# A change to a kernel

A Trainium2 kernel in raw Bass. Each change is traced through the code before it is run; then its result is given, and at the end why.

## The inputs

From the reference program:

~~~python
D_MODEL = 1024
BATCH = 1
SEQ = 256
DEPTH = 2
CHUNK = 64
Q_BLOCK = 128
PLE_DIM = 256
ROPE_THETA = 10000.0
EPS = 1e-6
MLA_HEADS = 8
MLA_NOPE_DIM = 64
MLA_ROPE_DIM = 32
MLA_QK_DIM = MLA_NOPE_DIM + MLA_ROPE_DIM
MLA_V_DIM = 64
MLA_Q_RANK = 256
MLA_KV_RANK = 128
DIFF_HEADS = 4
DIFF_HEAD_DIM = 64
DIFF_V_DIM = 2 * DIFF_HEAD_DIM
MIX_WIDTH = MLA_HEADS * MLA_V_DIM + DIFF_HEADS * DIFF_V_DIM
IN_SPLITS = (MLA_Q_RANK, MLA_KV_RANK, MLA_ROPE_DIM,
             DIFF_HEADS * 2 * DIFF_HEAD_DIM, DIFF_HEADS * 2 * DIFF_HEAD_DIM,
             DIFF_HEADS * DIFF_V_DIM)
IN_WIDTH = sum(IN_SPLITS)
N_GROUPS = 4
EXPERTS_PER_GROUP = 8
TOP_K_IN_GROUP = 2
EXPERT_FF = 256
kernel_name = "hymba_mla_diffattn_hier_moe_ple"
_drawn_inputs = setup_inputs
def setup_inputs(seed: int = 0) -> dict:
    key = jax.random.key(seed)
    ks = iter(jax.random.split(key, 40))
    f32 = jnp.float32
    def nrm(shape, scale):
        return jax.random.normal(next(ks), shape, f32) * scale
    def gain(shape):
        return 1.0 + 0.02 * jax.random.normal(next(ks), shape, f32)
    L, D = DEPTH, D_MODEL
    x = nrm((BATCH, SEQ, D), 1.0)
    p = nrm((DEPTH, BATCH, SEQ, PLE_DIM), 1.0)
    offset = jax.random.randint(next(ks), (BATCH, 1), 0, 64, dtype=jnp.int32) * CHUNK
    positions = (offset + jnp.arange(SEQ, dtype=jnp.int32)[None, :]).astype(jnp.int32)
    G, EP, F = N_GROUPS, EXPERTS_PER_GROUP, EXPERT_FF
    return {
        "x": x,
        "p": p,
        "positions": positions,
        "attn_norm": gain((L, D)),
        "w_in": nrm((L, D, IN_WIDTH), D ** -0.5),
        "q_a_norm": gain((L, MLA_Q_RANK)),
        "w_uq": nrm((L, MLA_Q_RANK, MLA_HEADS * MLA_QK_DIM), MLA_Q_RANK ** -0.5),
        "kv_a_norm": gain((L, MLA_KV_RANK)),
        "w_ukv": nrm((L, MLA_KV_RANK, MLA_HEADS * (MLA_NOPE_DIM + MLA_V_DIM)), MLA_KV_RANK ** -0.5),
        "mla_q_norm": gain((L, MLA_QK_DIM)),
        "mla_k_norm": gain((L, MLA_QK_DIM)),
        "diff_q_norm": gain((L, DIFF_HEAD_DIM)),
        "diff_k_norm": gain((L, DIFF_HEAD_DIM)),
        "lambda_q1": nrm((L, DIFF_HEAD_DIM), 0.1),
        "lambda_k1": nrm((L, DIFF_HEAD_DIM), 0.1),
        "lambda_q2": nrm((L, DIFF_HEAD_DIM), 0.1),
        "lambda_k2": nrm((L, DIFF_HEAD_DIM), 0.1),
        "diff_subln": gain((L, DIFF_V_DIM)),
        "w_out": nrm((L, MIX_WIDTH, D), MIX_WIDTH ** -0.5),
        "ffn_norm": gain((L, D)),
        "w_group": nrm((L, D, G), D ** -0.5),
        "b_group": nrm((L, G), 0.01),
        "w_router": nrm((L, D, G * EP), D ** -0.5),
        "b_router": nrm((L, G * EP), 0.01),
        "w_gate": nrm((L, G, EP, D, F), D ** -0.5),
        "w_up": nrm((L, G, EP, D, F), D ** -0.5),
        "w_down": nrm((L, G, EP, F, D), F ** -0.5),
        "ple_norm": gain((L, D)),
        "w_ple_gate": nrm((L, D, D), D ** -0.5),
        "w_ple_proj": nrm((L, PLE_DIM, D), PLE_DIM ** -0.5),
    }
def setup_inputs(seed=0):
    import zlib
    import numpy as np
    out = dict(_drawn_inputs(seed))
    spreads = {}
    factors = {'q_a_norm': 5.594,
     'kv_a_norm': 3.321,
     'mla_q_norm': 3.603,
     'mla_k_norm': 5.144,
     'b_group': 4.369,
     'b_router': 3.794,
     'ple_norm': 8.0}
    for name, (base, spread) in spreads.items():
        noise = np.random.default_rng([zlib.crc32(name.encode()), seed]).standard_normal(out[name].shape)
        drawn = base * np.exp(spread * noise) if base else spread * noise
        out[name] = __import__('jax').numpy.asarray(drawn.astype(out[name].dtype))
    for name, factor in factors.items():
        out[name] = (out[name] * factor).astype(out[name].dtype)
    return out
~~~

## The kernel

This version passes the check below. Parts that the changes do not touch are left out, as marked.

~~~python
import math
from contextlib import ExitStack
# ... lines 3 to 8 stand in the diff
AX = mybir.AxisListType
ds = bass.ds
P = 128
D = 1024
SEQ = 256
DEPTH = 2
TT = SEQ // P
KD = D // P
CHUNK = 64
EPS = 1e-6
PLE = 256
MH, NOPE, ROPE, MV = 8, 64, 32, 64
MQK = NOPE + ROPE
QR, KVR = 256, 128
DH, DHD = 4, 64
DV = 2 * DHD
MAPS = 2 * DH
SPLITS = [(0, 416), (416, 928), (928, 1440), (1440, 1952)]
NG, NEG, FF = 4, 8, 256
NE = NG * NEG
KF = FF // P
BLK = 64
# ... lines 31 to 39 stand in the diff
C_IOTA = C_MV + CHUNK
C_FM = C_IOTA + NSLOT
# ... lines 42 to 48 stand in the diff
TWO_PI_3 = 2.0 * math.pi - TWO_PI_1 - TWO_PI_2
ROUND = 12582912.0
PI = 3.1415925
def constants():
# ... lines 53 to 61 left out
    c[:, C_IOTA:C_IOTA + NSLOT] = np.arange(NSLOT)
    c[:, C_FM:C_FM + HB] = np.float32(10000.0) ** (-np.arange(0, ROPE, 2, dtype=np.float32) / ROPE)
# ... lines 64 to 72 stand in the diff
        kinds = [("z0", 2), ("z1", 2), ("z2", 2), ("z3", 2), ("uq", 1), ("ukv", 1), ("out0", 2), ("out1", 2)]
        kinds += [(("expert", e), 3) for e in range(NE)]
# ... lines 75 to 94 stand in the diff
T_BANK = (3, 4)
O_BANK = (1, 2)
DISP_BANK = (6, 7, 0, 1, 2, 3, 6, 7)
YT_BANK = (0, 1, 2, 3, 6, 7, 0, 1)
class Stage:
    def __init__(self, sem, n):
        self.sem, self.n = sem, n
    def at(self, layer, k=None):
        return self.sem, layer * self.n + (self.n if k is None else k)
def trunk_kernel(nc, x, p, positions, attn_norm, w_in, q_a_norm, w_uq, kv_a_norm, w_ukv, mla_q_norm,
# ... lines 105 to 107 left out
    with ExitStack() as ctx:
        def sb(name, shape, dt=F32):
            return ctx.enter_context(nc.sbuf_tensor(name, shape, dt))
        def sem(name):
            return ctx.enter_context(nc.semaphore(name))
        def stage(name, n):
            return Stage(sem(name), n)
        ctx.enter_context(nc.allow_non_contiguous_dma(reason="gains with one value per partition"))
        PS = ctx.enter_context(nc.psum_tensor("PS", [P, 8, CB], F32))
        ring = sb("ring", [P, RING * SLOT])
        cst = sb("cst", [P, NCONST])
# ... lines 119 to 131 left out
        g_diff = sb("g_diff", [P, DEPTH, 2, 2, DHD])
        bias = sb("bias", [P, DEPTH, NG + NE])
        w_rt = sb("w_rt", [P, DEPTH, KD, NG + NE])
# ... lines 135 to 141 stand in the diff
        trig_m = sb("trig_m", [P, 2, TT, 2, HB])
        trig_d = sb("trig_d", [P, 2, TT, 2, HD])
# ... lines 144 to 151 left out
        ods = sb("ods", [P, TT * DH])
        odr = sb("odr", [P, TT * DH])
# ... lines 154 to 160 stand in the diff
            v = area[:, used[0]:used[0] + n]
            used[0] += n
            assert used[0] <= AREA, used[0]
            return v
# ... lines 165 to 170 left out
        rtmp = part(1024)
# ... lines 172 to 186 left out
        ocat = sb("ocat", [P, TT, D])
        ocf = ocat[:, :, :].rearrange("p t n -> p (t n)")
# ... lines 189 to 203 left out
        used[0] = 0
        mTs = part(KD * (NSLOT + BLK)).rearrange("p (k s) -> p k s", k=KD)
        yTs = part(KD * (NSLOT + BLK)).rearrange("p (k s) -> p k s", k=KD)
# ... lines 207 to 231 stand in the diff
        one = {k: sem("one_" + k) for k in ("pow", "posf", "pTc0", "lamp", "lame", "ang", "sin", "trig", "gains")}
# ... lines 233 to 284 left out
        s_ctl = stage("ctl", 1)
# ... lines 286 to 288 left out
        s_Gc = stage("Gc", 1)
        s_disp = stage("disp", KD)
# ... lines 291 to 301 stand in the diff
        s_cmb = stage("cmb", 4)
        s_pp = stage("pp", 4)
        s_gt = stage("gt", 4)
        s_sg = stage("sg", 4)
        s_fin = stage("fin", 4)
        stored = sem("stored")
# ... lines 308 to 317 stand in the diff
            if idx < 4:
                a = 2 * (idx % 2)
# ... lines 320 to 338 stand in the diff
                    src = w_in[layer].rearrange("(p k) n -> p k n", k=KD)[:, :, a:b]
                    dst = slots(item, KD, b - a)
                elif kind == "uq":
                    src = w_uq[layer].rearrange("(p k) n -> p k n", k=2)
                    dst = slots(item, 2, MH * MQK)
                elif kind == "ukv":
                    src = w_ukv[layer]
                    dst = ring[:, s * SLOT:s * SLOT + 1024]
                elif kind[:3] == "out" or kind[:4] == "gate":
                    c = int(kind[-1])
                    w = w_out if kind[:3] == "out" else w_ple_gate
                    src = w[layer].rearrange("(p k) n -> p k n", k=KD)[:, :, c * CB:(c + 1) * CB]
                    dst = slots(item, KD, CB)
                else:
# ... lines 353 to 361 stand in the diff
                        dst = ring[:, s * SLOT:(s + 1) * SLOT]
                    else:
# ... lines 364 to 384 stand in the diff
                    sp.dma_start(out[0, t * P:(t + 1) * P, c * CB:(c + 1) * CB],
                                 h[:, t, c * CB:(c + 1) * CB]).then_inc(stored, 16)
            sp.wait_ge(stored, 16 * 2 * TT)
        @block.gpsimd
        def _(pool):
            chain = [0]
            s_chain = sem_pool
            def link(ins):
                chain[0] += 1
                ins.then_inc(s_chain, 1)
                pool.wait_ge(s_chain, chain[0])
            nc.gpsimd.memset(expo[:, :], -0.5).then_inc(one["pow"], 1)
            pool.wait_ge(one["pow"], 1)
            def root(dst, src, n, wait, done):
                pool.wait_ge(*wait)
                nc.gpsimd.tensor_tensor(dst, src, expo[:, 0:n], ALU.pow).then_inc(done.sem, 1)
            for l in range(DEPTH):
                root(rstd[:, :], mstat[:, :], TT, s_ms.at(l, 1), s_rs)
                pool.wait_ge(one["trig"], 6)
                pool.wait_ge(loaded["small"], 16 * N_SMALL)
# ... lines 405 to 443 left out
                pool.wait_ge(*s_hms.at(l, 5))
# ... lines 445 to 456 stand in the diff
                act.dma_start(dst, src).then_inc(loaded["small"], 16)
            for l in range(DEPTH):
# ... lines 459 to 481 left out
            def square_tiles(l, k):
                for t in range(TT):
                    if t == 0:
                        if k == 0 and l == 0:
                            act.wait_ge(loaded["x"], 32)
# ... lines 487 to 501 left out
            for l in range(DEPTH):
# ... lines 503 to 526 left out
                for t, b in enumerate((6, 0)):
# ... lines 528 to 532 left out
                    dst = qm[:, t, :].rearrange("p (b h n) -> p b h n", b=2, h=4)[:, :, :, 0:NOPE]
                    srcn = src.rearrange("p b (h n) -> p b h n", h=4)[:, :, :, 0:NOPE]
                    act.activation(dst, srcn, ACT.Copy).then_inc(s_qn.sem, 1)
                for t, b in enumerate((2, 4)):
# ... lines 537 to 540 left out
                    dst = junk.rearrange("p (t b h n) -> p t b h n", t=2, b=2, h=4)[:, t]
# ... lines 542 to 546 left out
                for j in range(6):
                    idx = 2 * j + 1
                    act.wait_ge(*s_hT.at(l, idx + 1))
                    rows, dst, gain = hT_dest(l, idx)
# ... lines 551 to 555 left out
                for m in range(16 + 1):
                    if m < 16:
# ... lines 558 to 560 left out
                        kind, hd = (0, m) if m < MAPS else (1, m - MAPS)
# ... lines 562 to 567 left out
                    if m >= 1 and (m - 1) % 2 == 1:
# ... lines 569 to 572 left out
                        act.activation(prT[:, 1, :], PS[:, 4, 0:384], ACT.Copy).then_inc(s_Ts.sem, 1)
# ... lines 574 to 585 left out
                for k in range(1, KD, 2):
                    act.wait_ge(*s_disp.at(l, k + 1))
# ... lines 588 to 600 stand in the diff
                square_tiles(l, 2)
# ... lines 602 to 607 left out
        def _(dve):
            chain = [0]
            def link(ins):
                chain[0] += 1
                ins.then_inc(sem_dve, 1)
# ... lines 613 to 624 stand in the diff
                    for cs in range(2):
                        ins = ts(ang[:, t, cs, :], freq, posf[:, t:t + 1], None, ALU.mult)
# ... lines 627 to 639 left out
                ts(red[:, :, :, :], red[:, :, :, :], PI, -PI, ALU.min, ALU.max).then_inc(one["ang"], 1)
            def rotary_tables():
                dve.wait_ge(one["sin"], 2)
                for dst, a, n in ((trig_m, 0, HB), (trig_d, HB, HD)):
                    cos, sin = trig_raw[:, :, 0, a:a + n], trig_raw[:, :, 1, a:a + n]
                    cp(dst[:, 0], cos.unsqueeze(2).broadcast_to([P, TT, 2, n])).then_inc(one["trig"], 1)
                    ts(dst[:, 1, :, 0, :], sin, -1.0, None, ALU.mult).then_inc(one["trig"], 1)
                    cp(dst[:, 1, :, 1, :], sin).then_inc(one["trig"], 1)
            def gains():
                dve.wait_ge(loaded["small"], 16 * N_SMALL)
                for l in range(DEPTH):
# ... lines 651 to 653 left out
                    for j in range(2):
                        link(tt(lamp[:, j, :], lamv[:, l, 2 * j, :], lamv[:, l, 2 * j + 1, :], ALU.mult))
                        red_(lams[:, l, j:j + 1], lamp[:, j, :], AX.X, ALU.add).then_inc(one["lamp"], 1)
                dve.wait_ge(one["lame"], 1)
# ... lines 658 to 661 left out
            def norm(l, k):
                dve.wait_ge(*s_sq_at(l, k))
                ts(mstat[:, :], ssh[:, :], 1.0 / D, EPS, ALU.mult, ALU.add).then_inc(s_ms.sem, 1)
                dve.wait_ge(*s_rs.at(l, k + 1))
                ts(hn[:, 1, :], h[:, 1, :], rstd[:, 1:2], None, ALU.mult).then_inc(s_hn1.sem, 1)
# ... lines 667 to 672 left out
            def head_ms(w, n):
                ts(ssq[:, w], ssq[:, w], 1.0 / n, EPS, ALU.mult, ALU.add).then_inc(s_hms.sem, 1)
# ... lines 675 to 684 left out
            for l in range(DEPTH):
                norm(l, 0)
# ... lines 687 to 695 stand in the diff
                ts(lms[:, TT:2 * TT], lss[:, TT:2 * TT], 1.0 / KVR, EPS, ALU.mult, ALU.add).then_inc(s_lms.sem, 1)
                link(cp(kr, bank(4, 2)[:, :, QR + KVR:QR + KVR + ROPE]))
                link(tt(krs[:, :, :], kr, kr, ALU.mult))
                red_(sskr[:, :], krs[:, :, :], AX.X, ALU.add).then_inc(s_kr.sem, 1)
# ... lines 700 to 717 left out
                ts(ckvT, PS[:, 5, 0:SEQ], g_ckv[:, l, 0:1], None, ALU.mult).then_inc(s_lTc.sem, 1)
# ... lines 719 to 732 left out
                for t, b in enumerate((6, 0)):
# ... lines 734 to 738 left out
                    dst = qm[:, t, :].rearrange("p (b h n) -> p b h n", b=2, h=4)[:, :, :, NOPE:MQK]
# ... lines 740 to 863 left out
                tt(R["dm"], R["m2"], R["m1"], ALU.subtract).then_inc(s_ra.sem, 1)
# ... lines 865 to 877 left out
                pos = PS[:, 5, 0:TT * NE].rearrange("p (t n) -> p t n", t=TT)
                for oh, t_, s in (("oh1", "t1", "s1"), ("oh2", "t2", "s2")):
                    link(tt(R[t_], R[oh], pos, ALU.mult))
                    link(red_(R[s], R[t_], AX.X, ALU.add))
                for t in range(TT):
                    link(ts(pdis[:, t, :], iota_slot, rt["s1"][:, t, :], None, ALU.is_equal))
# ... lines 884 to 897 stand in the diff
                    to = NE + 2 * NE * ((j + 1) % 2)
# ... lines 899 to 914 stand in the diff
                tt(GT, GT, gtmp, ALU.add).then_inc(s_GT.sem, 1)
# ... lines 916 to 931 stand in the diff
                for c in range(2):
# ... lines 933 to 948 left out
                dve.sem_inc(s_h.sem, 1)
        @block.tensor
        def _(pe):
            mm = nc.tensor.matmul
            def used():
                pe.drain().then_inc(weights_used, 1)
            def tr(dst, src, rows=P):
                return pe.transpose(dst, src, ident[0:rows, 0:rows] if rows < P else ident)
# ... lines 957 to 964 left out
            def aT_ready(l, n_):
# ... lines 966 to 977 stand in the diff
                transposed_pass(l, 0, hn)
                aT_ready(l, 0)
                for c, b in enumerate((4, 6, 0, 2)):
                    item = ITEM[l, f"z{c}"]
# ... lines 982 to 989 stand in the diff
                                     stop=(k == KD - 1))
# ... lines 991 to 1000 left out
                item = ITEM[l, "uq"]
# ... lines 1002 to 1012 left out
                item = ITEM[l, "ukv"]
# ... lines 1014 to 1101 left out
                for c in range(2):
                    item = ITEM[l, f"out{c}"]
# ... lines 1104 to 1129 left out
                mm(PS[:, 5, 3 * NE:4 * NE], ones, M1, start=False, stop=True).then_inc(s_pos.sem, 1)
                pe.wait_ge(*s_P.at(l))
                for k in range(KD):
                    if k >= 6:
                        pe.wait_ge(*(s_dv if k == 6 else s_da).at(l, 1))
# ... lines 1135 to 1140 stand in the diff
                for s in range(4):
                    for t in range(TT):
# ... lines 1143 to 1183 stand in the diff
                    s, half = j // 2, j % 2
                    for d in range(4):
                        ins = tr(PS[:, YT_BANK[j], d * P:(d + 1) * P], yTs[:, half * 4 + d, s * P:(s + 1) * P])
# ... lines 1187 to 1192 stand in the diff
                            ins = mm(bank(4 + 2 * c + t), G[:, s, t * P:(t + 1) * P], ys[:, s, c * CB:(c + 1) * CB],
                                     start=(s == 0), stop=(s == 3))
# ... lines 1195 to 1198 left out
                item = ITEM[l, "proj"]
                w = slots(item, 2, D)
                arrival(pe, item)
# ... lines 1202 to 1208 stand in the diff
                aT_ready(l, 3)
# ... lines 1210 to 1224 left out
def kernel(**inputs):
# ... lines 1226 to 1231 left out
    for name in _INS:
        a = _np.ascontiguousarray(inputs[name])
        arrays[f"in_{name}"] = a
        args.append(nc.dram_tensor(f"in_{name}", a.shape, _mybir.dt.from_np(a.dtype), kind="ExternalInput").ap())
    const = constants()
    arrays["in_const"] = const
    args.append(nc.dram_tensor("in_const", const.shape, _mybir.dt.float32, kind="ExternalInput").ap())
    args.append(nc.dram_tensor("out_0", (1, SEQ, D), _mybir.dt.float32, kind="ExternalOutput").ap())
# ... lines 1240 to 1242 left out
~~~

## The check

Each version is built for the chip and then run in the instruction-level simulator with its race detector on. The run must end, and the outputs must be finite and agree with the reference within bounds. A version can fail by a data race, a semaphore race, a deadlock, NaN or inf, wrong values, a read of memory that it has not written, or a refusal by the build. The simulator fills memory that was never written with NaN and refuses most reads of bytes that still belong to an earlier tile.

## Change 1, to the kernel above

~~~diff
--- before.py
+++ after.py
@@ -3,6 +3,7 @@
 import concourse.bass as bass
 from concourse import mybir
 F32 = mybir.dt.float32
+F32R = mybir.dt.float32r
 I32 = mybir.dt.int32
 ALU = mybir.AluOpType
 ACT = mybir.ActivationFunctionType
@@ -31,9 +32,14 @@
 NSLOT = 2 * SEQ
 CB = 512
 SLOT = 2048
-EPI = 4
-RING = 3 * EPI
-EXPERT_ITERS = NE // EPI
+REGIONS = 3
+RING = 3 * REGIONS
+CHUNKS = 6
+CH = 3 * SLOT // CHUNKS
+NBUF = 3
+POOL_CHUNKS = (2, 5)
+DVE_CHUNKS = tuple(c for c in range(CHUNKS) if c not in POOL_CHUNKS)
+MAXBLK = NE + NSLOT // BLK
 HB = ROPE // 2
 HD = DHD // 2
 C_ID, C_TRI, C_ONE, C_MU, C_MV = 0, 128, 256, 384, 512
@@ -42,7 +48,10 @@
 C_FD = C_FM + HB
 C_E32 = C_FD + HD
 C_G4 = C_E32 + NE
-NCONST = C_G4 + NG
+C_MOD = C_G4 + NG
+C_J = C_MOD + NE
+C_II = C_J + 1
+NCONST = C_II + P
 INV_2PI = 1.0 / (2.0 * math.pi)
 TWO_PI_1 = 6.28125
 TWO_PI_2 = 2029 / 2.0 ** 20
@@ -64,9 +73,12 @@
     c[:, C_FD:C_FD + HD] = np.float32(10000.0) ** (-np.arange(0, DHD, 2, dtype=np.float32) / DHD)
     c[:, C_E32:C_E32 + NE] = np.arange(NE)
     c[:, C_G4:C_G4 + NG] = np.arange(NG)
+    c[:, C_MOD:C_MOD + NE] = np.arange(NE) % REGIONS
+    c[:, C_J] = np.arange(P)
+    c[:, C_II:C_II + P] = np.tile(np.eye(BLK), (2, 2))
     return c
 def stream_plan():
-    items, pos, used = [], 0, 0
+    items, pos, used = {}, 0, 0
     owner = [0] * RING
     fills = [0] * RING
     for layer in range(DEPTH):
@@ -75,20 +87,23 @@
         kinds += [("proj", 1), ("gate0", 2), ("gate1", 2)]
         for kind, n in kinds:
             expert = isinstance(kind, tuple)
+            if kind == ("expert", 0):
+                pos += -pos % RING
             if not expert and pos % RING + n > RING:
                 pos += RING - pos % RING
             slots = [(pos + j) % RING for j in range(n)]
-            need = max(owner[s] for s in slots)
-            used += 1
+            dense = max([owner[s] for s in slots if not isinstance(owner[s], tuple)], default=0)
+            after = max([owner[s][1] for s in slots if isinstance(owner[s], tuple)], default=None)
+            if not expert:
+                used += 1
             for j, s in enumerate(slots):
-                owner[s] = used
-                if expert or j == 0:
+                owner[s] = kind if expert else used
+                if not expert and j == 0:
                     fills[s] += 1
-            items.append((layer, kind, slots, need, [fills[s] for s in slots], used))
+            items[layer, kind] = (slots, dense, after, [fills[s] for s in slots])
             pos += n
     return items
-ITEMS = stream_plan()
-ITEM = {(i[0], i[1]): i for i in ITEMS}
+ITEM = stream_plan()
 N_SMALL = DEPTH * (3 + DH + 4 + 12 + 4 + 4)
 HT_BANK = (6, 7, 0, 1, 2, 3, 4, 5, 6, 7, 0, 1)
 S_BANK = (5, 6, 7, 0)
@@ -135,7 +150,6 @@
         lams = sb("lams", [P, DEPTH, 2])
         lame = sb("lame", [P, DEPTH, 2])
         neglam = sb("neglam", [P, DEPTH])
-        pT = sb("pT", [P, DEPTH, 2, SEQ])
         posi = sb("posi", [P, TT], I32)
         posf = sb("posf", [P, TT])
         NF = HB + HD
@@ -154,7 +168,7 @@
         mstat = sb("mstat", [P, TT])
         rstd = sb("rstd", [P, TT])
         expo = sb("expo", [P, 32])
-        AREA = 12288
+        AREA = 11904
         area = sb("area", [P, AREA])
         used = [0]
         def part(n, **dims):
@@ -207,25 +221,38 @@
         ys = area[:, 0:4 * D].rearrange("p (s d) -> p s d", s=4)
         pdis = part(TT * NSLOT).rearrange("p (t s) -> p t s", t=TT)
         GT = part(TT * NSLOT).rearrange("p (t s) -> p t s", t=TT)
-        G = part(4 * SEQ).rearrange("p (s t) -> p s t", s=4)
+        G = pdis.rearrange("p t s -> p (t s)").rearrange("p (s t) -> p s t", s=4)
+        GTf = GT.rearrange("p t s -> p (t s)")
+        pin = GTf[:, 0:TT * PLE].rearrange("p (t n) -> p t n", t=TT)
+        pT = GTf[:, TT * PLE:2 * TT * PLE].rearrange("p (k t) -> p k t", k=2)
         gtmp = ocat[:, :, 0:NSLOT]
-        sg = ocat[:, 0, 0:KF * BLK]
-        hb = ocat[:, 1, 0:KF * BLK]
+        gur = ocf[:, 0:CB]
+        yraw = ocf[:, CB:CB + D]
+        sg = ocf[:, CB + D:CB + D + KF * BLK].rearrange("p (k s) -> p k s", k=KF)
+        hb = ocf[:, CB + D + KF * BLK:CB + D + 2 * KF * BLK].rearrange("p (k s) -> p k s", k=KF)
+        w_hi = sb("w_hi", [P, NBUF, CH], F32R)
+        w_lo = sb("w_lo", [P, NBUF, CH], F32R)
+        x_hl = sb("x_hl", [P, KD, 2 * BLK], F32R)
+        h_hl = sb("h_hl", [P, KF, 2 * BLK], F32R)
+        raw = ring[:, :].rearrange("p (r s n) -> p r s n", r=REGIONS, s=3)
         rt = {}
         for name, shape in dict(lg=NG + NE, gmax=1, geq=NG, gc=NG, gi=1, goh=NG, gd=NG, ge=NG, gs=1, gw=1, pen=NG,
                                 ml=NE, m1=1, eq=NE, c1=NE, i1=1, oh1=NE, ml2=NE, m2=1, c2=NE, i2=1, oh2=NE,
                                 dm=1, e2=1, w2=1, w1=1, den=1, M=NE, Mpre=NE, s1=1, s2=1, t1=NE, t2=NE).items():
             rt[name] = sb("rt_" + name, [P, TT, shape])
         Mp = sb("Mp", [P, NE])
-        cnt = sb("cnt", [1, 6, NE])
-        pfx = sb("pfx", [1, 8, NE])
+        cnt = sb("cnt", [P, 4, NE])
+        pfx = sb("pfx", [P, 4, NE])
+        boh = sb("boh", [P, 4, NE])
+        blk4 = sb("blk4", [P, 4])
         carry = sb("carry", [1, 1])
-        ctlf = sb("ctlf", [1, NE, 4])
-        ctl = sb("ctl", [1, NE * 4], I32)
+        ctl = sb("ctl", [4, 1 + P], I32)
+        ctle = sb("ctle", [1, NE + 2], I32)
+        ctlef = sb("ctlef", [1, NE + 2])
         sig = area[:, 4 * D:4 * D + 4 * CB].rearrange("p (j n) -> p j n", j=4)
         prod = area[:, 6 * D:6 * D + 4 * CB].rearrange("p (j n) -> p j n", j=4)
-        pin = rtmp.rearrange("p (l t n) -> p l t n", l=DEPTH, t=TT)
         arrived = [sem(f"arrived{s}") for s in range(RING)]
+        expert_arrived = [sem(f"expert_arrived{r}") for r in range(REGIONS)]
         weights_used = sem("weights_used")
         loaded = {k: sem("loaded_" + k) for k in ("x", "const", "p", "small")}
         sem_pool, sem_dve = sem("pool_order"), sem("dve_order")
@@ -291,11 +318,29 @@
         s_dv = stage("dv", KD // 2)
         s_da = stage("da", KD // 2)
         s_pad = stage("pad", 1)
-        s_gu = sem("gu")
+        s_Gl = stage("Gl", 1)
+        s_pTt = stage("pTt", 1)
+        s_pTc = stage("pTc", 1)
+        s_blkT = stage("blkT", 1)
+        s_blk = stage("blk", 1)
+        s_used = stage("moe_used", 1)
+        expert_ready = sem("expert_ready")
+        region_free = sem("region_free")
+        s_xh = sem("x_hi")
+        s_xl = sem("x_lo")
+        s_hi = sem("w_hi_ready")
+        s_lod = sem("w_lo_dve")
+        s_lop = sem("w_lo_pool")
+        s_ch = sem("chunk_used")
+        s_gue = sem("gu_copied")
+        s_B = sem("gu_turned")
         s_silu = sem("silu")
-        s_hid = sem("hid")
-        s_y = sem("y")
-        s_yc = sem("yc")
+        s_hs = sem("h_steps")
+        s_hl = sem("h_ready")
+        s_C = sem("down")
+        s_ye = sem("y_copied")
+        s_D = sem("y_turned")
+        s_yc = sem("y_placed")
         s_yT = stage("yT", 8)
         s_yv = stage("yv", 4)
         s_ya = stage("ya", 4)
@@ -308,10 +353,10 @@
         def bank(b, n=1):
             return PS[:, b, :] if n == 1 else PS[:, b:b + n, :]
         def slots(item, k, n):
-            s = item[2][0]
+            s = item[0][0]
             return ring[:, s * SLOT:s * SLOT + k * n].rearrange("p (k n) -> p k n", k=k)
         def arrival(eng, item):
-            eng.wait_ge(arrived[item[2][0]], 16 * item[4][0])
+            eng.wait_ge(arrived[item[0][0]], 16 * item[3][0])
         def s_sq_at(l, k):
             return s_sq.at(l, TT * (k + 1))
         def hT_dest(l, idx):
@@ -320,19 +365,33 @@
                 return P, (qTd if idx < 2 else kTd)[:, a:a + 2, :], None
             a = 2 * ((idx - 4) % 4)
             return MQK, (qTm if idx < 8 else kTm)[0:MQK, a:a + 2, :], None if idx < 8 else g_k[:, l:l + 1]
-        def column(first, b):
-            return nc.s_assert_within(first + b * BLK, 0, NSLOT, skip_runtime_bounds_check_because=
-                                      "a block starts at or before the last of the expert's slots")
+        def block_column(eng, j):
+            return eng.value_load(ctl[0:1, ds(j, 1)], min_val=0, max_val=NSLOT)
+        def block_counts(eng):
+            blocks = eng.value_load(ctle[0:1, NE:NE + 1], min_val=NE, max_val=MAXBLK)
+            before = eng.value_load(ctle[0:1, NE + 1:NE + 2], min_val=0, max_val=DEPTH * MAXBLK)
+            return blocks, before
+        def raw_chunk(region, c):
+            if c < 4:
+                return raw[:, ds(region, 1), 0:2, c * 512:(c + 1) * 512].rearrange("p o s n -> p (o s) n")
+            return raw[:, ds(region, 1), 2:3, (c - 4) * CH:(c - 3) * CH].rearrange("p o s n -> p (o s) n")
+        def part_chunk(t, c):
+            v = t[:, c % NBUF, :]
+            return v.rearrange("p (s n) -> p s n", s=2 if c < 4 else 1)
         block = ctx.enter_context(nc.Block())
         @block.sync
         def _(sp):
             for t in range(TT):
                 sp.dma_start(h[:, t, :], x[0, t * P:(t + 1) * P, :]).then_inc(loaded["x"], 16)
             sp.dma_start(cst[:, :], const).then_inc(loaded["const"], 16)
-            def load(item):
-                layer, kind, slot, need, _, _ = item
-                if need:
-                    sp.wait_ge(weights_used, need)
+            def load(layer, kind):
+                item = ITEM[layer, kind]
+                slot, dense, after, _ = item
+                if dense:
+                    sp.wait_ge(weights_used, dense)
+                if after is not None:
+                    sp.wait_ge(s_C, sp.value_load(ctle[0:1, after:after + 1], min_val=1, max_val=999) + 1)
+                    sp.sem_inc(region_free, 1)
                 s = slot[0]
                 if kind[0] == "z":
                     a, b = SPLITS[int(kind[1])]
@@ -353,9 +412,9 @@
                     src = w_ple_proj[layer].rearrange("(p k) n -> p k n", k=2)
                     dst = slots(item, 2, D)
                 sp.dma_start(dst, src).then_inc(arrived[s], 16)
-            def load_expert(layer, e, slot):
+            def load_expert(layer, e, region):
                 for part_, w in enumerate((w_gate, w_up, w_down)):
-                    s = slot[part_]
+                    s = 3 * region + part_
                     if part_ < 2:
                         src = w[layer].rearrange("g e (p k) f -> (g e) p (k f)", k=KD)[ds(e, 1)]
                         src = src.rearrange("o p n -> (o p) n")
@@ -364,21 +423,39 @@
                         src = w[layer].rearrange("g e (k p) d -> (g e) p k d", p=P)[ds(e, 1)]
                         src = src.rearrange("o p k d -> (o p) k d")
                         dst = ring[:, s * SLOT:(s + 1) * SLOT].rearrange("p (k d) -> p k d", k=KF)
-                    sp.dma_start(dst, src).then_inc(arrived[s], 16)
+                    sp.dma_start(dst, src).then_inc(expert_arrived[region], 16)
+            def ready(layer, region, turn):
+                fills = layer * len(range(region, NE, REGIONS)) + 1
+                sp.wait_ge(expert_arrived[region], (turn + fills) * (3 * 16))
+                sp.sem_inc(expert_ready, 1)
+            def next_expert(layer, e, region, turn):
+                over = sp.value_load(ctle[0:1, ds(e - REGIONS, 1)], min_val=1, max_val=999)
+                sp.wait_ge(s_C, over + 1)
+                sp.sem_inc(region_free, 1)
+                load_expert(layer, e, region)
+                before = (region - 1) % REGIONS
+                ready(layer, before, turn - (1 if region == 0 else 0))
             for layer in range(DEPTH):
                 for kind in ("z0", "z1", "z2", "z3", "uq", "ukv", "out0", "out1"):
-                    load(ITEM[layer, kind])
-                first = [ITEM[layer, ("expert", e)] for e in range(EPI)]
-                for e, item in enumerate(first):
-                    if item[3]:
-                        sp.wait_ge(weights_used, item[3])
-                    load_expert(layer, e, item[2])
-                with sp.Fori(1, EXPERT_ITERS) as i:
-                    for u, item in enumerate(first):
-                        sp.wait_ge(weights_used, i * EPI + (item[5] - EPI))
-                        load_expert(layer, i * EPI + u, item[2])
+                    load(layer, kind)
+                for e in range(REGIONS):
+                    dense = ITEM[layer, ("expert", e)][1]
+                    if dense:
+                        sp.wait_ge(weights_used, dense)
+                    load_expert(layer, e, e)
+                for e in range(REGIONS - 1):
+                    ready(layer, e, 0)
+                sp.wait_ge(*s_ctl.at(layer))
+                with sp.Fori(1, NE // REGIONS) as i:
+                    for r in range(REGIONS):
+                        next_expert(layer, i * REGIONS + r, r, i)
+                for e in range(NE // REGIONS * REGIONS, NE):
+                    next_expert(layer, e, e % REGIONS, e // REGIONS)
+                ready(layer, (NE - 1) % REGIONS, (NE - 1) // REGIONS)
+                sp.wait_ge(*s_Gc.at(layer))
+                sp.dma_start(pin, p[layer, 0].rearrange("(t p) n -> p t n", p=P)).then_inc(s_Gl.sem, 16)
                 for kind in ("proj", "gate0", "gate1"):
-                    load(ITEM[layer, kind])
+                    load(layer, kind)
             for t in range(TT):
                 for c in range(2):
                     sp.wait_ge(*s_fin.at(DEPTH - 1, 2 * t + c + 1))
@@ -445,12 +522,18 @@
                 nc.gpsimd.tensor_tensor(odr[:, :], ods[:, :], expo[:, 0:TT * DH], ALU.pow).then_inc(s_hrs.sem, 1)
                 root(rstd[:, :], mstat[:, :], TT, s_ms.at(l, 2), s_rs)
                 nc.gpsimd.memset(mTs[:, :, NSLOT:NSLOT + BLK], 0.0).then_inc(s_pad.sem, 1)
+                pool.wait_ge(*s_ctl.at(l))
+                blocks, before = block_counts(pool)
+                with pool.Fori(0, blocks) as j:
+                    region = pool.value_load(ctl[1:2, ds(j + 1, 1)], min_val=0, max_val=REGIONS - 1)
+                    for n, c in enumerate(POOL_CHUNKS):
+                        pool.wait_ge(s_hi, (before + j) * CHUNKS + (c + 1))
+                        nc.gpsimd.tensor_tensor(part_chunk(w_lo, c), raw_chunk(region, c),
+                                                part_chunk(w_hi, c).bitcast(F32), ALU.subtract).then_inc(s_lop, 1)
                 root(rstd[:, :], mstat[:, :], TT, s_ms.at(l, 3), s_rs)
         @block.scalar
         def _(act):
             act.dma_start(posi[:, :], positions.rearrange("b (t p) -> p (b t)", p=P)).then_inc(loaded["p"], 16)
-            for l in range(DEPTH):
-                act.dma_start(pin[:, l], p[l, 0].rearrange("(t p) n -> p t n", p=P)).then_inc(loaded["p"], 16)
             n = [0]
             def small_load(dst, src):
                 n[0] += 1
@@ -588,13 +671,24 @@
                     act.activation(mTs[:, k, 0:NSLOT], PS[:, DISP_BANK[k], :], ACT.Copy,
                                    scale=g_in[:, l, 2, k:k + 1]).then_inc(s_da.sem, 1)
                 act.wait_ge(*s_ctl.at(l))
-                with act.Fori(0, NE) as e:
-                    nb = act.value_load(ctl[0:1, ds(e * 4 + 1, 1)], min_val=1, max_val=4)
-                    base = act.value_load(ctl[0:1, ds(e * 4 + 2, 1)], min_val=0, max_val=96)
-                    with act.Fori(0, nb) as b:
-                        act.wait_ge(s_gu, base + b + 1)
-                        act.wait_ge(s_hid, base + b)
-                        act.activation(sg, PS[:, 4, 0:KF * BLK], ACT.Silu).then_inc(s_silu, 1)
+                act.wait_ge(*s_dv.at(l))
+                act.wait_ge(*s_pad.at(l))
+                blocks, before = block_counts(act)
+                with act.Fori(0, blocks) as j:
+                    first = block_column(act, j + 1)
+                    region = act.value_load(ctl[1:2, ds(j + 1, 1)], min_val=0, max_val=REGIONS - 1)
+                    expert = act.value_load(ctl[2:3, ds(j + 1, 1)], min_val=1, max_val=NE)
+                    act.wait_ge(s_ch, (before + j) * CHUNKS + 1)
+                    act.activation(x_hl[:, :, 0:BLK], mTs[:, :, ds(first, BLK)], ACT.Copy).then_inc(s_xh, 1)
+                    act.wait_ge(expert_ready, expert + l * NE)
+                    for c in range(CHUNKS):
+                        act.wait_ge(s_ch, (before + j) * CHUNKS + (c + 1))
+                        act.activation(part_chunk(w_hi, c), raw_chunk(region, c), ACT.Copy).then_inc(s_hi, 1)
+                    act.wait_ge(s_ch, (before + j) * CHUNKS + (4 + NBUF))
+                    act.activation(gur, PS[:, 4, :], ACT.Copy).then_inc(s_gue, 1)
+                    act.wait_ge(s_B, before + j + 1)
+                    act.activation(sg, PS[:, 5, :].rearrange("p (q s) -> p q s", q=4)[:, 0:KF, 0:BLK],
+                                   ACT.Silu).then_inc(s_silu, 1)
                 for j in range(4):
                     act.wait_ge(*s_yT.at(l, 2 * j + 2))
                     act.activation(ys[:, j, CB:2 * CB], PS[:, YT_BANK[2 * j + 1], :], ACT.Copy).then_inc(s_ya.sem, 1)
@@ -613,12 +707,16 @@
                 dve.wait_ge(sem_dve, chain[0])
             tt, ts, stt = nc.vector.tensor_tensor, nc.vector.tensor_scalar, nc.vector.scalar_tensor_tensor
             cp, red_ = nc.vector.tensor_copy, nc.vector.tensor_reduce
+            dve.sem_inc(s_ch, NBUF)
+            dve.sem_inc(s_C, 1)
+            dve.sem_inc(s_D, 1)
+            dve.sem_inc(s_yc, 1)
             nc.vector.memset(g_in[0:64, :, 1, :], 1.0)
             nc.vector.memset(g_k[:, :], 1.0)
             link(nc.vector.memset(carry[:, :], 0.0))
             def rotary_angles():
                 dve.wait_ge(loaded["const"], 16)
-                dve.wait_ge(loaded["p"], 16 * (1 + DEPTH))
+                dve.wait_ge(loaded["p"], 16)
                 link(cp(posf[:, :], posi[:, :]))
                 freq = cst[:, C_FM:C_FM + NF]
                 for t in range(TT):
@@ -687,9 +785,7 @@
                 if l == 0:
                     rotary_tables()
                     gains()
-                    dve.wait_ge(one["pTc0"], 1)
-                    cp(pT[:, :, :, :].rearrange("p l k t -> p (l k t)"),
-                       bank(6, 2).rearrange("p b n -> p (b n)")).then_inc(one["gains"], 1)
+                    dve.sem_inc(one["gains"], 1)
                 evac_pass(l, 0)
                 dve.wait_ge(*s_lsq.at(l))
                 ts(lms[:, 0:TT], lss[:, 0:TT], 1.0 / QR, EPS, ALU.mult, ALU.add)
@@ -884,14 +980,13 @@
                     ins = stt(out=pdis[:, t, :], in0=iota_slot, scalar=rt["s2"][:, t, :], in1=pdis[:, t, :],
                               op0=ALU.is_equal, op1=ALU.add)
                 ins.then_inc(s_P.sem, 1)
-                off = PS[0:1, 5, 2 * NE:3 * NE]
-                link(cp(cnt[:, 0, :], PS[0:1, 5, 3 * NE:4 * NE]))
-                link(ts(cnt[:, 1, :], cnt[:, 0, :], BLK + 0.5, 1.0, ALU.is_gt, ALU.add))
-                link(stt(out=cnt[:, 2, :], in0=cnt[:, 0, :], scalar=2 * BLK + 0.5, in1=cnt[:, 1, :], op0=ALU.is_gt, op1=ALU.add))
-                link(stt(out=cnt[:, 3, :], in0=cnt[:, 0, :], scalar=3 * BLK + 0.5, in1=cnt[:, 2, :], op0=ALU.is_gt, op1=ALU.add))
-                blocks = cnt[:, 3, :]
+                off, cnts = PS[:, 5, 2 * NE:3 * NE], PS[:, 5, 3 * NE:4 * NE]
+                link(ts(cnt[:, 0, :], cnts, BLK + 0.5, 1.0, ALU.is_gt, ALU.add))
+                link(stt(out=cnt[:, 1, :], in0=cnts, scalar=2 * BLK + 0.5, in1=cnt[:, 0, :], op0=ALU.is_gt, op1=ALU.add))
+                link(stt(out=cnt[:, 2, :], in0=cnts, scalar=3 * BLK + 0.5, in1=cnt[:, 1, :], op0=ALU.is_gt, op1=ALU.add))
+                per = cnt[:, 2, :]
                 link(nc.vector.memset(pfx[:, :, :], 0.0))
-                link(cp(pfx[:, 1, :], blocks))
+                link(cp(pfx[:, 1, :], per))
                 flat = pfx[:, :, :].rearrange("p a n -> p (a n)")
                 at = NE
                 for j in range(5):
@@ -899,16 +994,30 @@
                     link(tt(flat[:, to:to + NE], flat[:, at:at + NE], flat[:, at - 2 ** j:at + NE - 2 ** j], ALU.add))
                     at = to
                 run = flat[:, at:at + NE]
-                cp(ctlf[:, :, 0], off)
-                cp(ctlf[:, :, 1], blocks)
-                nc.vector.memset(ctlf[:, :, 3], 0.0)
-                link(stt(out=ctlf[:, :, 2], in0=run, scalar=carry[:, 0:1], in1=blocks, op0=ALU.add, op1=ALU.subtract))
-                link(ts(carry[:, :], flat[:, at + NE - 1:at + NE], carry[:, 0:1], None, ALU.add))
-                cp(ctl[:, :], ctlf[:, :, :].rearrange("p e c -> p (e c)")).then_inc(s_ctl.sem, 1)
+                jcol = cst[:, C_J:C_J + 1]
+                link(ts(boh[:, 0, :], run, jcol, None, ALU.is_le))
+                link(red_(blk4[:, 3:4], boh[:, 0, :], AX.X, ALU.add))
+                link(ts(boh[:, 1, :], cst[:, C_E32:C_E32 + NE], blk4[:, 3:4], None, ALU.is_equal))
+                link(tt(boh[:, 2, :], run, per, ALU.subtract))
+                link(stt(out=boh[:, 2, :], in0=boh[:, 2, :], scalar=-float(BLK), in1=off, op0=ALU.mult, op1=ALU.add))
+                link(tt(boh[:, 2, :], boh[:, 2, :], boh[:, 1, :], ALU.mult))
+                link(red_(blk4[:, 0:1], boh[:, 2, :], AX.X, ALU.add))
+                link(stt(out=blk4[:, 0:1], in0=jcol, scalar=float(BLK), in1=blk4[:, 0:1], op0=ALU.mult, op1=ALU.add))
+                link(tt(boh[:, 3, :], boh[:, 1, :], cst[:, C_MOD:C_MOD + NE], ALU.mult))
+                link(red_(blk4[:, 1:2], boh[:, 3, :], AX.X, ALU.add))
+                ts(blk4[:, 2:3], blk4[:, 3:4], 1.0, None, ALU.add).then_inc(s_blk.sem, 1)
+                link(ts(ctlef[:, 0:NE], run[0:1], carry[:, 0:1], None, ALU.add))
+                cp(ctlef[:, NE:NE + 1], run[0:1, NE - 1:NE])
+                link(cp(ctlef[:, NE + 1:NE + 2], carry[:, :]))
+                link(ts(carry[:, :], run[0:1, NE - 1:NE], carry[:, 0:1], None, ALU.add))
+                cp(ctle[:, :], ctlef[:, :])
+                nc.vector.memset(ctl[:, 0:1], 0)
                 for k in range(0, KD, 2):
                     dve.wait_ge(*s_disp.at(l, k + 1))
                     ts(mTs[:, k, 0:NSLOT], PS[:, DISP_BANK[k], :], g_in[:, l, 2, k:k + 1], None,
                        ALU.mult).then_inc(s_dv.sem, 1)
+                dve.wait_ge(*s_blkT.at(l))
+                cp(ctl[:, 1:1 + P], PS[0:4, 5, 4 * NE:4 * NE + P]).then_inc(s_ctl.sem, 1)
                 for t in range(TT):
                     ts(GT[:, t, :], iota_slot, rt["s1"][:, t, :], rt["w1"][:, t, :], ALU.is_equal, ALU.mult)
                     link(ts(gtmp[:, t, :], iota_slot, rt["s2"][:, t, :], rt["w2"][:, t, :], ALU.is_equal, ALU.mult))
@@ -916,16 +1025,45 @@
                 dve.wait_ge(*s_GTt.at(l))
                 cp(G.rearrange("p s t -> p (s t)"), bank(0, 2).rearrange("p b n -> p (b n)")).then_inc(s_Gc.sem, 1)
                 dve.wait_ge(*s_ctl.at(l))
-                with dve.Fori(0, NE) as e:
-                    first = dve.value_load(ctl[0:1, ds(e * 4, 1)], min_val=0, max_val=NSLOT)
-                    nb = dve.value_load(ctl[0:1, ds(e * 4 + 1, 1)], min_val=1, max_val=4)
-                    base = dve.value_load(ctl[0:1, ds(e * 4 + 2, 1)], min_val=0, max_val=96)
-                    with dve.Fori(0, nb) as b:
-                        dve.wait_ge(s_silu, base + b + 1)
-                        tt(hb, sg, PS[:, 4, KF * BLK:2 * KF * BLK], ALU.mult).then_inc(s_hid, 1)
-                        dve.wait_ge(s_y, base + b + 1)
-                        cp(yTs[:, :, ds(column(first, b), BLK)],
-                           PS[:, 5, :].rearrange("p (k s) -> p k s", k=KD)).then_inc(s_yc, 1)
+                dve.wait_ge(*s_da.at(l))
+                blocks, before = block_counts(dve)
+                def copy_y(at):
+                    dve.wait_ge(s_C, at + 1)
+                    dve.wait_ge(s_D, at + (l + 1))
+                    cp(yraw, bank(6, 2).rearrange("p b n -> p (b n)")).then_inc(s_ye, 1)
+                def place_y(at, j):
+                    col = block_column(dve, j)
+                    dve.wait_ge(s_D, at + (l + 2))
+                    cp(yTs[:, :, ds(col, BLK)],
+                       bank(0, 2).rearrange("p b (k s) -> p (b k) s", s=2 * BLK)[:, :, 0:BLK]).then_inc(s_yc, 1)
+                def low_part(at, region, c):
+                    dve.wait_ge(s_hi, at * CHUNKS + (c + 1))
+                    tt(part_chunk(w_lo, c), raw_chunk(region, c), part_chunk(w_hi, c).bitcast(F32),
+                       ALU.subtract).then_inc(s_lod, 1)
+                with dve.Fori(0, blocks) as j:
+                    at = before + j
+                    first = block_column(dve, j + 1)
+                    region = dve.value_load(ctl[1:2, ds(j + 1, 1)], min_val=0, max_val=REGIONS - 1)
+                    dve.wait_ge(s_xh, at + 1)
+                    tt(x_hl[:, :, BLK:2 * BLK], mTs[:, :, ds(first, BLK)], x_hl[:, :, 0:BLK].bitcast(F32),
+                       ALU.subtract).then_inc(s_xl, 1)
+                    for c in DVE_CHUNKS[0:2]:
+                        low_part(at, region, c)
+                    copy_y(at)
+                    for c in DVE_CHUNKS[2:]:
+                        low_part(at, region, c)
+                    dve.wait_ge(s_silu, at + 1)
+                    tt(hb, sg, PS[:, 5, :].rearrange("p (q s) -> p q s", q=4)[:, KF:2 * KF, 0:BLK],
+                       ALU.mult).then_inc(s_hs, 1)
+                    dve.wait_ge(s_hs, at * 2 + 1)
+                    cp(h_hl[:, :, 0:BLK], hb).then_inc(s_hs, 1)
+                    dve.wait_ge(s_hs, at * 2 + 2)
+                    tt(h_hl[:, :, BLK:2 * BLK], hb, h_hl[:, :, 0:BLK].bitcast(F32), ALU.subtract).then_inc(s_hl, 1)
+                    place_y(at, j)
+                copy_y(before + blocks)
+                place_y(before + blocks, blocks)
+                dve.wait_ge(*s_pTt.at(l))
+                cp(pT.rearrange("p k t -> p (k t)"), PS[:, 5, :]).then_inc(s_pTc.sem, 1)
                 for j in range(4):
                     dve.wait_ge(*s_yT.at(l, 2 * j + 1))
                     cp(ys[:, j, 0:CB], PS[:, YT_BANK[2 * j], :]).then_inc(s_yv.sem, 1)
@@ -966,12 +1104,6 @@
                 pe.wait_ge(*s_aTv.at(l, 2 * n_ + 2))
                 pe.wait_ge(*s_aTs.at(l, 2 * n_ + 2))
             pe.wait_ge(loaded["const"], 16)
-            pe.wait_ge(loaded["p"], 16 * (1 + DEPTH))
-            for l in range(DEPTH):
-                for k in range(2):
-                    for t in range(TT):
-                        ins = tr(PS[:, 6 + l, k * SEQ + t * P:k * SEQ + (t + 1) * P], pin[:, l, t, k::2])
-            ins.then_inc(one["pTc0"], 1)
             for l in range(DEPTH):
                 pe.wait_ge(*s_hn0.at(l, 1))
                 pe.wait_ge(*s_hn1.at(l, 1))
@@ -982,8 +1114,6 @@
                     n = SPLITS[c][1] - SPLITS[c][0]
                     w = slots(item, KD, n)
                     arrival(pe, item)
-                    if c == 1 and l == 0:
-                        pe.wait_ge(one["gains"], 1)
                     for t in range(TT):
                         for k in range(KD):
                             ins = mm(PS[:, b + t, 0:n], aT[:, k, t * P:(t + 1) * P], w[:, k, :], start=(k == 0),
@@ -1135,6 +1265,8 @@
                     for t in range(TT):
                         ins = mm(bank(DISP_BANK[k]), hn[:, t, k::KD], pdis[:, t, :], start=(t == 0), stop=(t == TT - 1))
                     ins.then_inc(s_disp.sem, 1)
+                pe.wait_ge(*s_blk.at(l))
+                tr(PS[0:4, 5, 4 * NE:4 * NE + P], blk4[:, :]).then_inc(s_blkT.sem, 1)
                 pe.wait_ge(*s_GT.at(l))
                 pe.wait_ge(*s_dv.at(l))
                 pe.wait_ge(*s_da.at(l))
@@ -1143,41 +1275,55 @@
                         c = (s % 2) * SEQ + t * P
                         ins = tr(PS[:, s // 2, c:c + P], GT[:, t, s * P:(s + 1) * P])
                 ins.then_inc(s_GTt.sem, 1)
-                pe.wait_ge(*s_pad.at(l))
                 pe.wait_ge(*s_ctl.at(l))
-                first = [ITEM[l, ("expert", e)] for e in range(EPI)]
-                with pe.Fori(0, EXPERT_ITERS) as i:
-                    for u, item in enumerate(first):
-                        s0, s1, s2 = item[2]
-                        wg = ring[:, s0 * SLOT:(s0 + 1) * SLOT].rearrange("p (k f) -> p k f", k=KD)
-                        wu = ring[:, s1 * SLOT:(s1 + 1) * SLOT].rearrange("p (k f) -> p k f", k=KD)
-                        wd = ring[:, s2 * SLOT:(s2 + 1) * SLOT].rearrange("p (k d) -> p k d", k=KF)
-                        at = (i * EPI + u) * 4
-                        off = pe.value_load(ctl[0:1, ds(at, 1)], min_val=0, max_val=NSLOT)
-                        nb = pe.value_load(ctl[0:1, ds(at + 1, 1)], min_val=1, max_val=4)
-                        base = pe.value_load(ctl[0:1, ds(at + 2, 1)], min_val=0, max_val=96)
-                        with pe.Fori(0, nb) as b:
-                            for part_ in range(2):
-                                pe.wait_ge(arrived[item[2][part_]], i * 16 + 16 * item[4][part_])
-                            for q in range(2 * KF):
-                                w = (wg, wu)[q // KF]
-                                for k in range(KD):
-                                    ins = mm(PS[:, 4, q * BLK:(q + 1) * BLK], w[:, k, (q % KF) * P:(q % KF + 1) * P],
-                                             mTs[:, k, ds(column(off, b), BLK)], start=(k == 0), stop=(k == KD - 1))
-                            ins.then_inc(s_gu, 1)
-                            pe.wait_ge(s_hid, base + b + 1)
-                            pe.wait_ge(s_yc, base + b)
-                            pe.wait_ge(arrived[item[2][2]], i * 16 + 16 * item[4][2])
-                            for d in range(KD):
-                                for k in range(KF):
-                                    ins = mm(PS[:, 5, d * BLK:(d + 1) * BLK], wd[:, k, d * P:(d + 1) * P],
-                                             hb[:, k * BLK:(k + 1) * BLK], start=(k == 0), stop=(k == KF - 1))
-                            ins.then_inc(s_y, 1)
-                        used()
                 pe.wait_ge(*s_Gc.at(l))
-                last = pe.value_load(ctl[0:1, 4 * NE - 2:4 * NE - 1], min_val=0, max_val=96)
-                nlast = pe.value_load(ctl[0:1, 4 * NE - 3:4 * NE - 2], min_val=1, max_val=4)
-                pe.wait_ge(s_yc, last + nlast)
+                blocks, before = block_counts(pe)
+                def chunk(at, c):
+                    if c in POOL_CHUNKS:
+                        pe.wait_ge(s_lop, at * len(POOL_CHUNKS) + (POOL_CHUNKS.index(c) + 1))
+                    else:
+                        pe.wait_ge(s_lod, at * len(DVE_CHUNKS) + (DVE_CHUNKS.index(c) + 1))
+                    for n in range(2):
+                        for half, w in enumerate((w_hi, w_lo)):
+                            if c < 4:
+                                v = w[:, c % NBUF, :].rearrange("p (s k f) -> p s k f", s=2, k=2)[:, :, n, :]
+                                ins = mm(PS[:, 4, :], x_hl[:, 2 * c + n, :], v, start=(c == 0 and n == 0 and half == 0),
+                                         stop=(c == 3 and n == 1 and half == 1))
+                            else:
+                                v = w[:, c % NBUF, n * CB:(n + 1) * CB]
+                                ins = mm(PS[:, 6 + n, :], h_hl[:, c - 4, :], v, start=(c == 4 and half == 0),
+                                         stop=(c == 5 and half == 1))
+                    ins.then_inc(s_ch, 1)
+                    return ins
+                pair = cst[:, C_II:C_II + P]
+                def turn_y(at):
+                    pe.wait_ge(s_ye, at + (l + 1))
+                    pe.wait_ge(s_yc, at + (l + 1))
+                    for d in range(KD):
+                        ins = mm(PS[:, d // 4, d % 4 * P:(d % 4 + 1) * P], yraw[:, d * P:(d + 1) * P], pair,
+                                 start=True, stop=True)
+                    ins.then_inc(s_D, 1)
+                with pe.Fori(0, blocks) as j:
+                    at = before + j
+                    pe.wait_ge(s_xl, at + 1)
+                    for c in range(4):
+                        chunk(at, c)
+                    pe.wait_ge(s_gue, at + 1)
+                    for q in range(2 * KF):
+                        ins = mm(PS[:, 5, q * P:(q + 1) * P], gur[:, q * P:(q + 1) * P], pair, start=True, stop=True)
+                    ins.then_inc(s_B, 1)
+                    turn_y(at)
+                    pe.wait_ge(s_hl, at + 1)
+                    for c in range(4, 6):
+                        ins = chunk(at, c)
+                    pe.drain().then_inc(s_C, 1)
+                turn_y(before + blocks)
+                pe.wait_ge(s_Gl.sem, 16 * (l + 1))
+                for k in range(2):
+                    for t in range(TT):
+                        ins = tr(PS[:, 5, k * SEQ + t * P:k * SEQ + (t + 1) * P], pin[:, t, k::2])
+                ins.then_inc(s_pTt.sem, 1)
+                pe.wait_ge(s_yc, before + blocks + (l + 2))
                 for j in range(8):
                     if j >= 6:
                         pe.wait_ge(*(s_yv if j == 6 else s_ya).at(l, 1))
@@ -1187,6 +1333,7 @@
                     ins.then_inc(s_yT.sem, 1)
                 pe.wait_ge(*s_yv.at(l))
                 pe.wait_ge(*s_ya.at(l))
+                pe.wait_ge(*s_pTc.at(l))
                 for c in range(2):
                     for t in range(TT):
                         for s in range(4):
@@ -1202,7 +1349,7 @@
                 for t in range(TT):
                     for c in range(2):
                         for k in range(2):
-                            ins = mm(bank(4 + 2 * t + c), pT[:, l, k, t * P:(t + 1) * P], w[:, k, c * CB:(c + 1) * CB],
+                            ins = mm(bank(4 + 2 * t + c), pT[:, k, t * P:(t + 1) * P], w[:, k, c * CB:(c + 1) * CB],
                                      start=(k == 0), stop=(k == 1))
                         ins.then_inc(s_pp.sem, 1)
                 used()
~~~

### Trace

1. Hunks in order.
- Constants: F32R, REGIONS=3, RING=9, CHUNKS=6, CH=1024, NBUF=3; C_MOD, C_J, C_II.
- `stream_plan`: items keyed by (layer, kind); experts tracked by tuple owners.
- Buffers: pT leaves its own tensor; AREA is 11904; G aliases pdis; pin and pT alias GT; gur, yraw, sg, hb alias ocat; w_hi, w_lo, x_hl, h_hl are added.
- Routing: ctl [4,129], ctle and blk4 are new.
- SP: expert loads per region, `expert_ready`, `s_C` waits, pin load per layer.
- Pool: low parts of chunks 2 and 5.
- ACT: x_hl high half, w_hi, gur, sg.
- DVE: block table, low parts, copy_y, hb/h_hl, place_y, pT.
- PE: blkT transpose, chunk matmuls (banks 4, 6, 7), pair turns (banks 5, 0, 1), pT transpose; the opening pin transposes are removed.

2. Ring plan. Layer 0's dense items end at pos 14; `pos += -pos % RING` gives 18, so expert e takes region e % 3. After 96 slots the position is 6 mod 9: proj takes 6, gate0 7-8, gate1 0-1. Layer 1's z0 takes 2-3, owned by experts 30 and 31, so `after` is 31 and SP reads layer 0's ctle[31]. DVE rewrites ctle only after layer 1's attention, which needs that load's arrival. The order holds.

3. Expert arrivals. `fills = layer * len(range(region, NE, REGIONS)) + 1` uses counts 11, 11, 10. Experts 0 and 1 are signalled before the loop, e=3 signals expert 2, e=4 signals expert 3, e=31 signals expert 30, and the last `ready(layer, 1, 10)` signals 31. A region's next load is issued after its previous `ready`, so 48 per fill identifies the complete fill. `s_C >= over + 1`, with one preset increment, means all blocks through e-3 are done. Expert 2 needs only expert 0's release: no cycle.

4. Block table. pfx has 128 columns; targets go 96, 32, 96, 32, 96, so `run` fits. The column is off + 64(j - first block). The largest block count is at most 40. With a zero-count expert at offset 512 the read is 512..575, inside mTs's 576. Column 0 of ctl is zeroed for place_y at j=0. Its garbage in slots 0..63 is finite (old dispatch banks) and is overwritten by block 0. DVE reads `off` and `cnts` before `s_blk`; PE writes bank 5 after it. The `off` producer for partitions 1..127 is in left-out lines.

5. Chunk buffers. `s_ch` starts at 3. At `at`=0, c=3, ACT waits for 4, so chunk 0 is used before slot 0 is rewritten. For c=5 it waits for 6: chunk 2 is used. The wait for 7 means chunk 3 is done, so gur reads a finished bank 4. In block 1, `6+1` means chunks 0..3 of block 0 are used, so x_hl may be rewritten. w_lo for chunk c follows `s_hi`, which follows the same wait. Pool's chunk 2 count is at*2+1 and DVE's chunk 4 count is at*4+4; both match the PE tests.

6. Pipelined y. s_C, s_D and s_yc begin at 1. Block 0 of layer 0: copy_y passes 1 and 1, s_ye becomes 1; turn_y passes s_ye>=1 and s_yc>=1, s_D becomes 2; place_y needs 2. In a middle block copy_y(at) needs the previous block's drain. The last extra turn leaves s_yc at blocks+2, which is what PE awaits before the YT transposes. In layer 1 the l+1 and l+2 terms absorb layer 0's extra turn. No wait is short.

7. PSUM. Bank 4: PE waits `s_gue` before the next block. Bank 5: `s_hl` follows DVE's hb, which follows ACT's silu. Banks 6/7: chunk 4 follows `s_hl`, issued after copy_y; DVE's first read of bank 7 follows `s_da`. Banks 0/1: `s_Gc`, then `s_yc`. Closed on every pair.

8. Arithmetic. x_hl's 128 columns are 64 high rows and 64 low rows; w_hi and w_lo accumulate together. `pair` adds rows s and s+64 while turning. Chunk c<4 holds k=2c and 2c+1 of gate and up, giving gate in columns 0..255 and up in 256..511. The numbers agree with the former product. The f32r operands are written by instructions with F32R outputs.

9. Space, in bytes per partition. Freed: ring 24576, pT 4096, AREA 1536. Added: w_hi and w_lo 24576, x_hl 4096, h_hl 1024, cst 644, and the small routing tensors less than they replace. The total falls slightly. The area's second layout ends at column 11264.

10. pin and pT. SP loads pin after `s_Gc`, which follows PE's reads of GT. pT is written after `s_pTt` and PE waits `s_pTc`. The removed waits on `loaded["p"]` and `pTc0` go with the removed transposes. Another waiter of `one["gains"]` could lie in unprinted lines.

11. mTs inputs. ACT now reads mTs: `act.activation(x_hl[:, :, 0:BLK], mTs[:, :, ds(first, BLK)], ACT.Copy)`, all eight k. Even k are DVE's, covered by `act.wait_ge(*s_dv.at(l))`; the pad is Pool's, covered by `s_pad`. Who covers the odd k? ACT itself wrote them just above: `act.activation(mTs[:, k, 0:NSLOT], ...).then_inc(s_da.sem, 1)`, and ACT does not wait on `s_da`.

12. Does another wait imply it? `s_ctl` comes from DVE after `s_blkT`; PE reaches blkT after `s_disp` 8 and `s_blk`, having waited only `s_da.at(l, 1)` (k=1) at k=7. That says nothing about k=3, 5, 7. `s_dv` is DVE's alone and `s_pad` Pool's. `s_ch >= 1` holds from the preset 3, and in layer 1 `before*6 + 1` is met by layer 0's chunks. `expert_ready` is waited later. DVE and PE do wait on `s_da.at(l)`, but ACT's j=0 read depends on neither wait.

13. Does ACT's own queue close it? The Trainium skill's VectorE page says a same-engine read after write is not made safe by program order and needs a semaphore, and gives a ScalarE accumulator output read stale by the next op. Strict FIFO is an order of instructions, not of visibility. This kernel fences DVE and Pool dependences the same way (`link`, `s_hs`). So mTs[:, 7, 0:64] at j=0 is read with no wait on its write. From block 1 on, `s_ch` needs PE's chunks, which follow `s_xl` and DVE's `s_da` wait, so only the first block is exposed.

14. DVE's counterpart: its x_hl low half reads even k that DVE wrote, but `s_xh` follows ACT's `s_dv` wait, and `s_da` is waited explicitly. That side is ordered, which leaves ACT's side alone.

15. Weighing. The handshakes, counts and banks hold. The one unordered access is ACT's first mTs read after its own `s_da` writes, in layer 0, met before any block finishes. Forecast: the race detector reports a data race there. The remaining doubt is whether ScalarE's in-order execution is accepted by the detector as ordering; in that case the version should pass.

Verdict before the run: it fails with a data race (chance of passing: 36 in 100).

### Result

The version failed with a data race.

~~~text
RaceCondition: Single-core race (core 0)
READ(area) without proper synchronization with prior op WRITE(area) which is Activation instruction #150, but this READ is only synchronized with Activation instructions through #149.
Prior Instruction I-1001 : ACT Activation wait:S[disp]>=4 out=[dt.float32@area_set+1728:[[11904, 128], [1, 512]]] in=[dt.float32@PS_set+512:[[4096, 128], [1, 512]], 0, dt.float32@g_in_set+19:[[64, 128], [1, 1]], 0] func=ActivationFunctionType.Copy  update:S[da]++1
Current Instruction I-1088 : ACT Activation out=[dt.float32r@x_hl_set:[[1024, 128], [128, 8], [1, 64]]] in=[dt.float32@area_set:R[Activation_tmp_1086][[11904, 128], [576, 8], [1, 64]], 0, 1, 0] func=ActivationFunctionType.Copy  update:S[x_hi]++1
~~~

## Trying a fix

Steps 11 to 13 found this fault. I-1088 is ACT's x_hl read of mTs; I-1001, waiting S[disp]>=4, is k=3, since area offset 1728 = 3 * 576. Synchronization ends at #149, matching step 12's k=1 coverage. The repair below supplies ACT's own wait for all s_da.

~~~diff
--- before.py
+++ after.py
@@ -673,4 +673,5 @@
                 act.wait_ge(*s_ctl.at(l))
                 act.wait_ge(*s_dv.at(l))
+                act.wait_ge(*s_da.at(l))
                 act.wait_ge(*s_pad.at(l))
                 blocks, before = block_counts(act)
~~~

s_da.at(l) asks for 4 * (l + 1), the completions of k=1, 3, 5, 7 in every layer so far, so all of ACT's mTs writes precede its first x_hl read. Those increments come from instructions already issued above the wait, so no cycle arises, and no space or count changes. The remaining risk is a second fault later in the expert loop or in layer 1, such as a buffer reused across layers, or the f32r arithmetic; the printed handshakes show none. Chance of passing: 80 in 100.

The patched version passed the check.

The run confirms that ACT's wait on all four `s_da` counts removes the race and that the check finds no later fault; the patched version was not run on a chip. The patch cures the fault and adds no more order than needed, since the first read takes all eight k. It gives up no part of the change. The wait could equally stand anywhere between the odd-k writes and `act.activation(x_hl[:, :, 0:BLK], ...)`.

## Why change 1 failed

The rule comes from the message: issue order on ACT does not order a read after its own write. The Trainium skill's VectorE page agrees for DVE and for one ScalarE case. In the kernel before the change ACT did not read mTs in the expert loop; PE did, behind `pe.wait_ge(*s_da.at(l))`.

Chip harm is unclear: several waits stand between the writes and the read, and the failing version was not run on a chip.

The trace in hindsight. Steps 11 to 13 decided it, and they hold: the odd k are ACT's own writes, and only k = 1 is reached through PE's `s_da.at(l, 1)`.

The result settles the doubt in step 15: the detector does not accept ScalarE's queue order. Step 15 places the unordered read in layer 0 alone, which is too narrow: the first block of layer 1 has the same read with no wait on that layer's k = 3, 5 and 7, and the patch covers both layers. Step 4 leaves the producer of `off` on partitions 1 to 127 to left-out lines, and step 10 leaves other waiters of `one["gains"]` there. The patched version still has both places, so in the simulator neither fails.

To carry over. When an engine newly reads a buffer that it partly wrote itself, check that each of its own writes which the read takes is covered by an explicit drain or by a wait, either on its own completion semaphore or on another semaphore whose increment follows that write's completion. Trace how many of those writes each indirect wait really covers.
